# A change to a kernel

A Trainium2 kernel in raw Bass. Each change is traced through the code before it is run; then its result is given, and at the end why.

## The inputs

From the reference program:

~~~python
D_MODEL = 1024
BATCH = 1
SEQ = 256
DEPTH = 2
GRID_W = 64
CTX_LEN = 256
MIX_WIDTH = D_MODEL
A_WIDTH = MIX_WIDTH // 2
B_WIDTH = MIX_WIDTH - A_WIDTH
SHORT_CONV_W = 3
CONFORMER_CONV_W = 31
AB_IN = 3 * A_WIDTH + 2 * B_WIDTH
C_HEAD_DIM = 64
C_V_DIM = 2 * C_HEAD_DIM
C_HEADS = (MIX_WIDTH // 2) // C_V_DIM
C_QK = C_HEADS * 2 * C_HEAD_DIM
C_V = C_HEADS * C_V_DIM
HY_WIDTH = MIX_WIDTH - C_V
CD_IN = 2 * C_QK + C_V + 3 * HY_WIDTH
Q_BLOCK = 128
ROPE_THETA = 10000.0
HY_BANDS = 16
HY_EMB = 2 * HY_BANDS + 1
HY_ORDER = 64
HY_MIN_DECAY = math.log(1e-2) / 1.5
HY_MAX_DECAY = math.log(1e-2) / 0.3
N_EXPERTS = 16
EXPERT_FF = 1024
EC_CAPACITY = 2
NORM_EPS = 1e-6
SUBLN_EPS = 1e-5
NA_HEADS = 8
NA_HEAD_DIM = 64
NA_WIN_ROWS = 8
NA_WIN_COLS = 16
NA_QCOL_BLOCK = NA_WIN_COLS
NA_KCOL_BLOCK = 2 * NA_WIN_COLS
SW_HEADS = 8
SW_KV_HEADS = 2
SW_HEAD_DIM = 64
SW_WINDOW = 128
SW_BLOCK = 128
REL_BUCKETS = 32
REL_MAX_DIST = 128
D_FF = 2816
N_BRANCHES = 2
EPS = 1e-6
NEG = -1e30
def setup_inputs(seed=0):
    out = dict(first_inputs(seed))
    for name, value in second_inputs(seed + 1).items():
        if name != "x":
            out[name + "_2"] = value
    return out
def setup_inputs(seed=0):
    import zlib
    import numpy as np
    out = dict(_drawn_inputs(seed))
    spreads = {}
    factors = {'conv_b_bias': 7.278,
     'ln_b_g': 2.731,
     'ln_b_b': 8.0,
     'g_q': 4.969,
     'g_k': 5.701,
     'lam_q2': 8.0,
     'lam_k2': 6.277,
     'g_subln': 3.351,
     'hf_b1': 3.569,
     'hf_freq': 4.902,
     'hf_b2': 2.731,
     'mix_norm_2': 3.719,
     'b_gate_2': 8.0,
     'na_q_norm_2': 8.0,
     'na_k_norm_2': 8.0,
     'na_rpb_2': 4.141,
     'sw_q_norm_2': 8.0,
     'sw_k_norm_2': 8.0,
     'sw_sink_2': 8.0,
     't5_rel_table_2': 8.0}
    for name, (base, spread) in spreads.items():
        noise = np.random.default_rng([zlib.crc32(name.encode()), seed]).standard_normal(out[name].shape)
        drawn = base * np.exp(spread * noise) if base else spread * noise
        out[name] = jnp.asarray(drawn.astype(out[name].dtype))
    for name, factor in factors.items():
        out[name] = (out[name] * factor).astype(out[name].dtype)
    return out
~~~

## The kernel

This version passes the check below. Parts that the changes do not touch are left out, as marked.

~~~python
import math
from contextlib import contextmanager
import numpy as np
import concourse.bass as bass
from concourse import mybir
F32 = mybir.dt.float32
ACT = mybir.ActivationFunctionType
ALU = mybir.AluOpType
AX = mybir.AxisListType
ET = mybir.EngineType
P = 128
D = 1024
KB = D // P
T = 256
NS = 2
TT = T // P
# ... lines 17 to 19 left out
NE, CAP = 16, 32
# ... lines 21 to 33 left out
SLOTS, SLOT = 12, 2048
# ... lines 35 to 47 left out
LVEC, NLVEC = columns(("ffn1_norm", KB), ("mix_norm", KB), ("ffn2_norm", KB), ("b_gate", 2 * KB),
                      ("na_q_norm", 1), ("na_k_norm", 1), ("sw_q_norm", 1), ("sw_k_norm", 1))
KEPT, NKEPT = columns(("ident", P), ("ones", P), ("halves", P), ("rope_swap", P), ("slot_no", CAP))
# ... lines 51 to 71 left out
def pack_layer_vectors(a):
    lots = []
    for l in range(LAYERS):
        col = {n: blocks(a[n + "_2"][l]) for n in ("ffn1_norm", "mix_norm", "ffn2_norm", "b_gate")}
        col |= {n: twice(a[n + "_2"][l]) for n in ("na_q_norm", "na_k_norm", "sw_q_norm", "sw_k_norm")}
# ... lines 77 to 81 left out
def kept_constants():
    halves = np.kron(np.eye(2), np.ones((DH, DH)))
# ... lines 84 to 87 left out
    return np.concatenate([np.eye(P), np.ones((P, P)), halves, swap, slot_no], axis=1).astype(np.float32)
# ... lines 89 to 123 left out
class Count:
# ... lines 125 to 127 left out
    def step(self, ins, steps=1):
        ins.then_inc(self.sem, self.unit * steps)
        self.n += steps
        return self.here()
# ... lines 132 to 142 left out
class Queue:
# ... lines 144 to 149 left out
    def after(self, *marks, turn=None):
        for m in marks:
            if m is None:
                continue
            if isinstance(m, (list, tuple)):
                self.after(*m, turn=turn)
                continue
            if m.loop is None:
                v = m.value()
                if v == 0:
                    continue
                if self.past.get(m.count, 0) >= v or (m.count in self.past_turn):
                    continue
                self.past[m.count] = v
            elif turn is not None:
                v = m.value(turn)
            elif m.loop is self.loop:
                if self.past_turn.get(m.count, 0) >= m.n:
                    continue
                self.past_turn[m.count] = m.n
                v = m.value(self.turn)
            else:
                v = m.value(m.loop.turns - 1)
                if self.past.get(m.count, 0) >= v:
                    continue
                self.past[m.count] = v
            self.eng.wait_ge(m.count.sem, v)
    def done(self, ins):
        return self.count.step(ins)
    def last(self):
        return [c.here() for c in self.counts]
# ... lines 181 to 198 left out
def program(nc, a, out, known):
# ... lines 200 to 207 left out
    U = hold("normed", NS * KB * T)[:, :].rearrange("p (s k t) -> p s k t", s=NS, k=KB)
# ... lines 209 to 217 left out
    MAIN, SUB = 0, 1
    arena = hold("arena", ARENA)
    banks = [nc.alloc_psum_tensor(f"bank{b}", [P, 512], F32) for b in range(8)]
    bank_read = [None] * 8
# ... lines 222 to 227 left out
    ident, ones, halves = kept("ident"), kept("ones"), kept("halves")
    class Carve:
        def __init__(self, at=0, end=ARENA, mem=None):
            self.at, self.end, self.mem = at, end, arena[:, :] if mem is None else mem
        def __call__(self, *shape):
            n = math.prod(shape)
            self.at += n
            assert self.at <= self.end, (self.at, self.end)
            part = self.mem[:, self.at - n:self.at]
            if len(shape) == 1:
                return part
            names = "abcd"[:len(shape)]
            return part.rearrange(f"p ({' '.join(names)}) -> p {' '.join(names)}", **dict(zip(names, shape)))
    landed = [Count(nc, f"landed{s}", 16) for s in range(SLOTS)]
    chunks_read = Count(nc, "chunks_read")
    pe.counts.append(chunks_read)
    issued = [0]
    def fetch(src):
        slot, k = issued[0] % SLOTS, src.shape[0] // P
        issued[0] += 1
        if issued[0] > SLOTS:
            sp.after(Mark(chunks_read, issued[0] - SLOTS, chunks_read.loop))
        tile = ring[:, slot * SLOT:(slot + 1) * SLOT].rearrange("p (k n) -> p k n", k=k)
        return tile, landed[slot].step(nc.sync.dma_start(tile, src.rearrange("(k p) n -> p k n", p=P)))
    def meet():
        marks = [q.last() for q in (pe, act, dve)]
        for q in workers:
            q.after(marks)
    def mm(o, lhsT, rhs, start, stop):
        return nc.tensor.matmul(o, lhsT, rhs, start=start, stop=stop, skip_group_check=True)
# ... lines 258 to 260 left out
    def A(o, x, func, *marks, bias=None, scale=None, accum=None):
        act.after(*marks)
        kw = {}
        if bias is not None:
            kw["bias"] = bias
        if scale is not None:
            kw["scale"] = scale
        if accum is not None:
            kw["accum_out"] = accum
        return act.done(nc.scalar.activation(o, x, func, **kw))
# ... lines 271 to 273 left out
    def copy_v(o, x, *marks):
        dve.after(*marks)
        return dve.done(nc.vector.tensor_copy(o, x))
# ... lines 277 to 283 left out
        return dve.done(nc.vector.scalar_tensor_tensor(out=o, in0=x, scalar=s, in1=y, op0=op0, op1=op1))
# ... lines 285 to 289 left out
        return dve.done(nc.vector.tensor_reduce(o, x, AX.X, op, negate=negate))
# ... lines 291 to 296 left out
    def load(count, dst, src, q=act, after=()):
        q.after(*after)
        return count.step(q.eng.dma_start(dst, src))
# ... lines 300 to 303 left out
    carve = Carve(0, ARENA - NMIDDLE - 2048 - TT * 2 * T)
# ... lines 305 to 307 left out
    top = Carve(carve.end)
# ... lines 309 to 314 left out
    fill(eps_columns[:, MAIN:MAIN + 1], EPS)
    m_eps = fill(eps_columns[:, SUB:SUB + 1], SUB_EPS)
    m = fill(cond, 0.0)
    A(cond[:, :, 0], vec("c", 0, KB), ACT.Silu, m, m_vec)
    m_cond = A(cond[:, :, 1], vec("c_ctx", 0, KB), ACT.Silu)
# ... lines 320 to 323 left out
    def ada_steps(l, pair):
        bank = banks[ADA_BANK]
        pe.after(m_cond)
        pe.after(bank_read[ADA_BANK])
        for h in range(2):
            c0 = D * (2 * pair + h)
            for r in range(KB // 2):
                w, there = fetch(a["w_ada"][l, 2 * P * r:2 * P * (r + 1), c0:c0 + D])
                pe.after(there)
                for kk in range(2):
                    k = 2 * r + kk
                    for half in range(2):
                        j = 2 * h + half
                        ins = mm(bank[32 * j:32 * j + 32, :], cond[:, k, :],
                                 w[:, kk, 512 * half:512 * half + 512], k == 0, k == KB - 1)
                m = chunks_read.step(ins)
# ... lines 340 to 345 left out
        turned = ada_turned.rearrange("p (c j s) -> p c j s", c=4, j=4)
        m = bank_read[TURN_BANK] = copy_a(turned, banks[TURN_BANK][:, :].rearrange("p (c j m) -> p c j m", c=4, j=4)[:, :, :, 0:NS],
                                          pe.done(ins), turned_read[0])
        yield
        for j in range(4):
            sec, k = 2 * pair + j // 2, 4 * (j % 2)
            bias = vec("b_ada", (l * 6 + sec) * KB + k, 4).rearrange("p (k o) -> p k o", o=1).broadcast_to([P, 4, NS])
            done = VV(MOD[:, l, sec, k:k + 4, :], turned[:, :, j, :], bias, ALU.add, marks=[m, m_vec])
        turned_read[0] = done
        yield done
    def fold(l, n, m):
        g = vec("g_ffn" if n else "g_mix", l * KB, KB)
        for s in range(NS):
            m = STT(FOLD[:, l, n, :, s], MOD[:, l, 3 * n + 1, :, s], 1.0, g, ALU.add, ALU.mult, marks=[m])
        return m
# ... lines 361 to 376 stand in the diff
            for i, s in enumerate(streams):
                v = STT(U[:, s, k, :], H[:, s, k, :], FOLD[:, l, n, k, s:s + 1], rinv[:, i * T:i * T + T],
                        ALU.mult, ALU.mult, marks=[m])
                v = A(U[:, s, k, :], U[:, s, k, :], ACT.Identity, v, bias=MOD[:, l, 3 * n, k, s:s + 1])
            out.append(v)
        return out
    def columns_of(w, c0, n=SLOT // KB):
        return w[:, c0:c0 + n]
    sq, rinv, mean = carve(1024), carve(512), carve(512)
    GI, SG, CA = carve(512), carve(512), carve(512)
    PA, PB = carve(NS, T + 2), carve(NS, T + TAPS_B - 1)
    Z = carve(JB, NS * T)
    Y = carve(KB, NS * T)
    act.after(m_x, m_ctx)
    dve.after(m_x, m_ctx)
    pe.after(m_kept)
    m_rms = rms(5, (0, 1), sq, rinv)
    fold(0, 0, ada(0, 0))
    u_ready = modulated(0, 0, (0, 1), rinv, [m_rms, dve.last()])
# ... lines 396 to 414 left out
    def sine(o, x, m):
# ... lines 416 to 421 left out
        return A(o, x, ACT.Sin, m)
    def long_filter():
        freq = vec("hf_freq")[0:64, :]
        m = m_filter
        for w, rows, x, bias in ((fw1, 33, z, "hf_b1"), (fw2, 64, hid, "hf_b2")):
            pe.after(m, bank_read[5])
            m = pe.done(mm(banks[5][0:64, 0:T], w[0:rows, 0:64], x[0:rows, :], True, True))
# ... lines 429 to 433 left out
        for t in range(TT):
            pe.after(bank_read[5 + t])
            m = pe.done(mm(banks[5 + t][:, :], hid[0:64, t * P:t * P + P], fw3[0:64, :], True, True))
# ... lines 437 to 439 left out
        for f in range(4):
            b = 5 + f % 2
            pe.after(bank_read[b])
            for t in range(TT):
                ins = mm(banks[b][:, :], dft[:, t, f * P:f * P + P], htok[:, t, :], t == 0, t == TT - 1)
# ... lines 445 to 450 left out
    w_in = a["w_in_ab"][0]
    GROUP = {"gate_out": 0, "gate_in": 1, "val": 2, "glu_a": 3, "glu_g": 4}
    both = lambda x: x.rearrange("p (s t) -> p s t", s=NS)
    def tap(name, k, j):
        return vec(name, k * JB + j)
    for jp in range(JB // 2):
        w = {g: fetch(columns_of(w_in, AW * GROUP[g] + 256 * jp)) for g in ("gate_in", "val", "glu_g", "glu_a", "gate_out")}
        for jj in range(2):
            j, got = 2 * jp + jj, {}
            for b, (g, (tile, there)) in enumerate(w.items()):
                pe.after(there)
                pe.after(bank_read[b])
                for k in range(KB):
                    pe.after(u_ready[k])
                    ins = mm(both(banks[b][:, :]), tile[:, k, P * jj:P * jj + P], U[:, :, k, :], k == 0, k == KB - 1)
                got[g] = (chunks_read if jj else pe.count).step(ins)
                if g == "gate_in":
                    m_gi = bank_read[b] = copy_a(GI, banks[b][:, :], got[g], dve.last())
                elif g == "val":
                    m_pa = bank_read[b] = VV(PA[:, :, 1:T + 1], both(banks[b][:, :]), both(GI), ALU.mult,
                                             marks=[got[g], m_gi, m_pads, dve.last()])
                elif g == "glu_g":
                    m_sg = bank_read[b] = A(SG, banks[b][:, :], ACT.Sigmoid, got[g], dve.last())
# ... lines 474 to 476 left out
            next(filter_steps)
# ... lines 478 to 488 left out
    beside = ada_steps(1, 1)
    next(beside)
    pe.after(m_z)
    pe.after(bank_read[0])
    for j in range(JB):
        ins = mm(banks[0][:, :], ones, Z[:, j, :], j == 0, j == JB - 1)
    m_mean = bank_read[0] = TS(mean, banks[0][:, :], 1.0 / AW, ALU.mult, marks=[pe.done(ins)])
    read = [None, None]
    pe.after(bank_read[1])
    for j in range(JB):
        m = VV(Z[:, j, :], Z[:, j, :], mean, ALU.subtract, marks=[m_mean])
        pe.after(A(sq[:, 512 * (j % 2):512 * (j % 2) + 512], Z[:, j, :], ACT.Square, m, read[j % 2]))
        read[j % 2] = pe.done(mm(banks[1][:, :], ones, sq[:, 512 * (j % 2):512 * (j % 2) + 512], j == 0, j == JB - 1))
    bank_read[1], m = inverse_rms(rinv, banks[1][:, :], 1.0 / AW, MAIN, read[1])
    next(beside)
    for j in range(JB):
        v = VV(Z[:, j, :], Z[:, j, :], rinv, ALU.mult, marks=[m])
        m_y = A(Y[:, JB + j, :], Z[:, j, :], ACT.Silu, v, bias=vec("ln_b_b", j), scale=vec("ln_b_g", j))
    next(beside)
    def project_back(w, rhs, l, streams, m):
        pe.after(m)
        for c in range(KB // 2):
            tile, there = fetch(columns_of(w, 256 * c))
            pe.after(there)
            for half in range(2):
                n, b = 2 * c + half, 2 + (2 * c + half) % 4
                pe.after(bank_read[b])
                w_ = len(streams) * T
                for k in range(KB):
                    ins = mm(banks[b][:, 0:w_], tile[:, k, P * half:P * half + P], rhs[:, k, :], k == 0, k == KB - 1)
                m = (chunks_read if half else pe.count).step(ins)
                for i, s in enumerate(streams):
                    bank_read[b] = STT(H[:, s, n, :], banks[b][:, i * T:i * T + T], MOD[:, l, 2, n, s:s + 1],
                                       H[:, s, n, :], ALU.mult, ALU.add, marks=[m])
# ... lines 523 to 529 stand in the diff
        weights = [a["w_gate"], a["w_up"], a["w_down"]]
        def chunk(g, e, which, r):
# ... lines 532 to 537 stand in the diff
        OH = carve(2 * S, NE * CAP)
        OHW = carve(2 * S, NE * CAP)
        SW = carve(NE // EG, S * T)
        SG, HH, HT = carve(512), carve(512), carve(4, 2 * CAP * 2)
        AF, POS, tmp = carve(TT, S * NE), carve(TT, S * NE), carve(TT * S, NE)
        W0, W1, mask, cum = carve(T), carve(T), carve(T), carve(T)
# ... lines 544 to 552 stand in the diff
            for i, s in enumerate(streams):
                c = (t * S + i) * NE
                for k in range(KB):
                    pe.after(u_ready[k])
                    ins = mm(banks[0][:, c:c + NE], U[:, s, k, P * t:P * t + P],
                             vec("w_router", (l * KB + k) * NE, NE), k == 0, k == KB - 1)
        m = pe.done(ins)
        for i, s in enumerate(streams):
            for t in range(TT):
                for half in range(2):
                    b = 1 + (2 * t + half) % 4
                    pe.after(bank_read[b])
                    for c in range(4):
                        ins = turn_over(banks[b][:, P * c:P * c + P], U[:, s, 4 * half + c, P * t:P * t + P])
                    m_turn = bank_read[b] = copy_a(U2T[:, 2 * i + t, 512 * half:512 * half + 512], banks[b][:, :],
                                                   pe.done(ins), u_ready[-1])
        for step in beside[0:1]:
            step()
        logits = banks[0][:, 0:TT * S * NE].rearrange("p (a e) -> p a e", e=NE)
        af = AF.rearrange("p t (s e) -> p (t s) e", e=NE)
        wide = lambda x: x.rearrange("p (a o) -> p a o", o=1).broadcast_to([P, TT * S, NE])
        m = RED(mx, logits, ALU.max, marks=[m])
        m = bank_read[0] = VV(tmp, logits, wide(mx), ALU.subtract, marks=[m])
        m = A(tmp, tmp, ACT.Exp, m)
        m = RED(sm, tmp, ALU.add, marks=[m])
        m = RECIP(sm, sm, m)
        m_af = VV(af, tmp, wide(sm), ALU.mult, marks=[m])
        R = S * NE
# ... lines 581 to 583 left out
        m = bank_read[5] = copy_v(W0[0:R, :], banks[5][0:R, 0:T], pe.done(ins))
        for step in beside[1:2]:
            step()
# ... lines 587 to 601 left out
        m = bank_read[6] = copy_v(POS.rearrange("p t r -> p (t r)"), banks[6][:, 0:TT * R], pe.done(ins))
        for step in beside[2:]:
            step()
        slot_no = kept("slot_no").rearrange("p (o j) -> p o j", o=1).broadcast_to([P, NE, CAP])
        for i in range(S):
# ... lines 607 to 611 left out
        for g in range(NE // EG):
            b = 1 + g
            pe.after(bank_read[b])
            for i in range(S):
                for t in range(TT):
                    ins = turn_over(banks[b][:, (2 * i + t) * P:(2 * i + t + 1) * P], OHW[:, 2 * i + t, P * g:P * g + P], m_ohw)
            bank_read[b] = copy_a(SW[:, g, :], banks[b][:, 0:S * T], pe.done(ins))
        GATE, UP, TURN, DOWN, OUT = 0, 1, 3, 4, 5
        XE = U[:, 0].rearrange("p k (e m) -> p k e m", e=EG)
        fill(XE, 0.0, m_turn)
        swf = SW.rearrange("p g n -> p (g n)")
        with turns_of(nc, f"experts{l}", NE // EG, [*workers, sp],
                      [*(q.count for q in workers), chunks_read, *landed], known, made) as (loop, g):
            meet()
            m_xe = []
            for q, b in enumerate((2, 5, 6, 7)):
                for k in (2 * q, 2 * q + 1):
                    for i in range(S):
                        c = S * P * (k % 2) + P * i
                        for t in range(TT):
                            ins = mm(banks[b][:, c:c + P], U2T[:, 2 * i + t, P * k:P * k + P],
                                     OH[:, 2 * i + t, bass.ds(g * P, P)], t == 0, t == TT - 1)
                m = pe.done(ins)
                for k in (2 * q, 2 * q + 1):
                    got = banks[b][:, S * P * (k % 2):S * P * (k % 2) + S * P].rearrange("p (i e j) -> p i e j", i=S, e=EG)
                    to = XE[:, k].rearrange("p e (i j) -> p i e j", i=NS)[:, 0:S]
                    m_xe.append((copy_v if q % 2 else copy_a)(to, got, m))
            read = {b: m_xe for b in range(8)}
            for e in range(EG):
                for which, b in ((0, GATE), (1, UP)):
                    if e > 0:
                        pe.after(read[b])
                    for r in range(KB // 2):
                        w = chunk(g, e, which, r)
                        for kk in range(2):
                            k = 2 * r + kk
                            pe.after(m_xe[k])
                            for half in range(2):
                                ins = mm(banks[b][64 * half:64 * half + 64, :], XE[:, k, e, :],
                                         w[:, kk, 512 * half:512 * half + 512], k == 0, k == KB - 1)
                        m = chunks_read.step(ins)
                    if which == 0:
                        m_sg = read[b] = A(SG, banks[b][:, :], ACT.Silu, m, dve.last())
# ... lines 655 to 659 left out
                m_ht = read[TURN] = copy_v(HT.rearrange("p a b -> p (a b)"), banks[TURN][:, :], pe.done(ins))
                pe.after(m_ht, read[DOWN])
                for r in range(KB // 2):
                    w = chunk(g, e, 2, r)
                    for kk in range(2):
                        k = 2 * r + kk
                        half, c = divmod(k, 4)
                        for out_half in range(2):
                            ins = mm(banks[DOWN][64 * out_half:64 * out_half + 64, :], HT[:, c, 64 * half:64 * half + 64],
                                     w[:, kk, 512 * out_half:512 * out_half + 512], k == 0, k == KB - 1)
                    m = chunks_read.step(ins)
                for i in range(S):
                    for out_half, copy in ((0, copy_a), (1, copy_v)):
# ... lines 673 to 675 left out
                read[DOWN] = (act.last(), dve.last())
            pe.after(act.last(), dve.last())
            for n in range(KB):
                b = OUT + n % 3
                if n >= 3:
                    pe.after(read[b])
                for i in range(S):
                    ins = mm(banks[b][:, T * i:T * i + T], YG[:, i, P * n:P * n + P],
                             swf[:, bass.ds(g * (S * T) + T * i, T)], True, True)
                m = pe.done(ins)
                for i, s in enumerate(streams):
                    read[b] = STT(H[:, s, n, :], banks[b][:, T * i:T * i + T], MOD[:, l, 5, n, s:s + 1], H[:, s, n, :],
                                  ALU.mult, ALU.add, marks=[m])
        issued[0] = chunks_read.n
# ... lines 690 to 696 stand in the diff
    V = carve(NS * TT, HEADS * P)
    at_var = carve.at
    var = carve(3072)
    reuse = Carve(at_var, at_var + 3072)
    Y, PT = reuse(KB, T), reuse(2 * TT, TT * P)
    PROD, GO = carve(JB, T), carve(JB, T)
    UT = carve(TT, AW)
    sq = carve(1024)
    rinv = carve(512)
    pad, gated = carve(2, T + 2), UT[:, 0, :]
    t1, t2 = sq[:, 0:512], sq[:, 512:1024]
    head_stats, lam, gq8, gsub = carve(2, 16), carve(4), carve(1), carve(1)
    u_ready = modulated(1, 0, (0, 1), rinv, rms(7, (0, 1), sq, rinv))
    ctx_u = U[:, 1].rearrange("p k t -> p (k t)")
    ctx_h = H[:, 1].rearrange("p k t -> p (k t)")
    exps = [x.rearrange("p (b n) -> p b n", b=4) for x in (ctx_u, U[:, 0].rearrange("p k t -> p (k t)"))]
    UF = ctx_h.rearrange("p (b n) -> p b n", b=4)
    w_in = a["w_in_cd"][0]
# ... lines 715 to 719 left out
    m = pe.done(mm(banks[6][:, 0:2], ones, lam[:, 0:2], True, True))
    m = bank_read[6] = A(lam[:, 2:4], banks[6][:, 0:2], ACT.Exp, m)
    m_lam = STT(lam[:, 0:1], lam[:, 2:3], LAM_INIT, lam[:, 3:4], ALU.add, ALU.subtract, marks=[m])
    def rope(x, b, tmp, m):
        pe.after(bank_read[b])
        pe.after(m)
        m = pe.done(mm(banks[b][:, 0:T], kept("rope_swap"), x, True, True))
        m = bank_read[b] = VV(tmp, banks[b][:, 0:T], SIN, ALU.mult, marks=[m, m_middle, dve.last()])
        m2 = VV(x, x, COS, ALU.mult, marks=[pe.last()])
        return VV(x, x, tmp, ALU.add, marks=[m, m2])
# ... lines 730 to 737 left out
    def norm_heads(x, h, b, n, at, gain, m):
        flat, inv, b2 = sq[:, 512 * (h % 2):512 * (h % 2) + n], var[:, at:at + n], 4 + h % 2
        m = bank_read[b] = A(flat, banks[b][:, 0:n], ACT.Square, m, pe.last())
        pe.after(bank_read[b2], m)
        m = pe.done(mm(banks[b2][:, 0:n], halves, flat, True, True))
        bank_read[b2], m = inverse_rms(inv, banks[b2][:, 0:n], 1.0 / DH, MAIN, m)
        m = STT(x, x, gain, inv, ALU.mult, ALU.mult, marks=[m, m_gq])
        to_rope.append(lambda: roped.append(rope(x[:, 0:T], 6 + h % 2, rinv[:, T * (h % 2):T * (h % 2) + T], m)))
    def project_heads(c0, dst, var_at, rhs, n, gain):
        for c in range(2):
            tile, there = fetch(columns_of(w_in, c0 + 256 * c))
            pe.after(there)
            for half in range(2):
                h = b = 2 * c + half
                pe.after(bank_read[b])
                for k in range(KB):
                    pe.after(u_ready[k])
                    ins = mm(banks[b][:, 0:n], tile[:, k, P * half:P * half + P], rhs(k), k == 0, k == KB - 1)
                m = (chunks_read if half else pe.count).step(ins)
# ... lines 757 to 760 left out
    project_heads(512, K, 1024, lambda k: U[:, :, k, :], 512, vec("g_k"))
    tiles = [fetch(columns_of(w_in, 1024 + 256 * c)) for c in range(2)]
    for s in range(NS):
        for t in range(TT):
            b = 6 + t
            pe.after(bank_read[b])
            for c, (tile, there) in enumerate(tiles):
                pe.after(there)
                for k in range(KB):
                    ins = mm(banks[b][:, 256 * c:256 * c + 256], U[:, s, k, P * t:P * t + P], tile[:, k, :],
                             k == 0, k == KB - 1)
            m_v = chunks_read.step(ins, 2) if (s, t) == (NS - 1, TT - 1) else pe.done(ins)
            m_vcopy = bank_read[b] = copy_v(V[:, 2 * s + t, :], banks[b][:, :], m_v)
            catch_up()
    project_heads(0, Q, 0, lambda k: U[:, 0, k, :], T, gq8)
    def short_conv(c):
        for n, (first, dst) in enumerate(((512, PROD), (1024, None), (0, GO))):
            tile, there = fetch(columns_of(w_in, 1536 + first + 256 * c))
# ... lines 779 to 781 left out
            for half in range(2):
                for k in range(KB):
                    ins = mm(banks[b][:, T * half:T * half + T], tile[:, k, P * half:P * half + P], U[:, 0, k, :],
                             k == 0, k == KB - 1)
            m = chunks_read.step(ins)
            m = bank_read[b] = copy_a(pad[:, :, 1:T + 1], banks[b][:, :].rearrange("p (c t) -> p c t", c=2), m, dve.last())
# ... lines 788 to 796 left out
    fill(pad, 0.0, act.last())
    m_pad = dve.last()
# ... lines 799 to 803 left out
    def scores(h, e_free):
# ... lines 805 to 807 left out
        for b in range(4):
            pe.after(bank_read[b])
            got.append(pe.done(mm(banks[b][:, :], Q[64 * (b % 2):64 * (b % 2) + 64, h, P * (b // 2):P * (b // 2) + P],
                                  K[64 * (b % 2):64 * (b % 2) + 64, h, :], True, True)))
        for b in range(4):
            m = RED(stat[:, b, 0:1], banks[b][:, :], ALU.max, marks=[got[b], e_free], negate=True)
            m = bank_read[b] = A(E[:, b, :], banks[b][:, :], ACT.Exp, m, bias=stat[:, b, 0:1], accum=stat[:, b, 1:2])
# ... lines 815 to 822 left out
    def values(h, m):
# ... lines 824 to 833 left out
        for kb in range(4):
            ins = mm(banks[5][:, 0:T], V[:, kb, P * h:P * h + P], PT[:, kb, :], kb == 0, kb == 3)
        got = pe.done(ins)
        m = A(Y[:, h, :], banks[5][:, 0:T], ACT.Square, got)
        pe.after(m)
        m = pe.done(mm(banks[5][:, T:2 * T], ones, Y[:, h, :], True, True))
        _, m = inverse_rms(Y[:, h, :], banks[5][:, T:2 * T], 1.0 / P, SUB, m)
        bank_read[5] = STT(Y[:, h, :], banks[5][:, 0:T], gsub, Y[:, h, :], ALU.mult, ALU.mult, marks=[m, m_gsub])
        return turned
    def spectrum(m):
# ... lines 844 to 850 left out
        for f in range(4):
            b = 6 + f % 2
            pe.after(bank_read[b])
            for t in range(TT):
                ins = mm(banks[b][:, :], dft[:, t, P * f:P * f + P], UT[:, t, :], t == 0, t == TT - 1)
            m = bank_read[b] = copy_v(UF[:, f, :], banks[b][:, :], pe.done(ins))
# ... lines 857 to 865 left out
    def back_in_time(m):
        pe.after(m, m_middle)
        for blk in range(JB):
            b = 6 + blk % 2
            pe.after(bank_read[b])
            for f in range(4):
                ins = mm(banks[b][:, 0:T], UF[:, f, P * blk:P * blk + P], idft[:, f, :], f == 0, f == 3)
# ... lines 873 to 876 left out
    p0 = scores(0, pe.last())
    m_prod = short_conv(1)
    p1 = scores(1, pe.last())
# ... lines 880 to 886 left out
    attention_done = [q.last() for q in (pe, act, dve)]
    values(3, p3)
    carve = Carve()
# ... lines 890 to 895 left out
    by_the_way = Carve(0, KB * T, ctx_u)
# ... lines 897 to 901 left out
            load(in_late, hot, a["late"][:, 1024:1536], pool),
            load(in_late, table[0:32, :], a["t5_rel_table_2"], pool)][-1]
    project_back(a["w_out_cd"][0], Y, 1, (0,), [m_hy, dve.last()])
    pe.after(bank_read[0])
    pe.after(late)
    m = pe.done(mm(banks[0][0:SW_H, :], table[0:32, :], hot[0:32, :], True, True))
    m = bank_read[0] = copy_a(dist[0:SW_H, :], banks[0][0:SW_H, :], m)
    scratch = nc.dram_tensor("distance_bias", (SW_H, 2 * T), F32, kind="Internal").ap()
    m = load(out_dist, scratch, dist[0:SW_H, :], pool, [m])
    for t in range(TT):
        pairs = bass.AP(tensor=scratch.tensor, offset=P - P * t, ap=[[1, P], [2 * T, SW_H], [1, T]])
        m_pairs = load(in_bias, SW_BIAS[:, :, t, :], pairs, pool, [m])
    for t in range(TT):
        pool.after(m_pairs)
# ... lines 916 to 922 stand in the diff
    OUT2 = U[:, 1]
    merged = H[:, 1]
    free_g = Carve(0, 2 * KB * T, GATES.rearrange("p n t -> p (n t)"))
    var, rinv = free_g(13, T), free_g(T)
    sg = [GATES.rearrange("p n t -> p (n t)")[:, 512 * n:512 * n + 512] for n in range(2)]
    heads = Carve(0, FB * T, HID.rearrange("p n t -> p (n t)"))
    QA, KA, QS, KS, KSX = heads(4, T), heads(4, T), heads(4, T), heads(T), heads(T)
    VA, VS = heads(TT, 512), heads(TT, P)
    sq = spare[:, 0:1024]
    SC = [spare[:, 512 * n:512 * n + 512].rearrange("p (t k) -> p t k", t=TT) for n in range(2)]
    PT = [spare[:, 1024 + 512 * n:1536 + 512 * n].rearrange("p (k q) -> p k q", k=TT) for n in range(2)]
    g8 = small[:, 0:2]
    stats = small[:, 16:16 + 16 * 8]
    in_bias_na = counted("in_na_bias")
    def now(name, i=0):
        c = LVEC[name][0] + i
        return cur[:, c:c + 1]
# ... lines 940 to 948 left out
        return x.rearrange("p (n q) -> p n q", q=P)[:, :, ::-1]
    with turns_of(nc, "layers", LAYERS, [*workers, sp],
                  [*(q.count for q in workers), chunks_read, *landed, in_bias_na], known, made) as (loop, l):
        meet()
        first = issued[0]
        read = {b: None for b in range(8)}
        def chunk(w, rows, cols):
            tile, there = fetch(w[l, rows, cols])
            pe.after(there)
            return tile
        def wide(w, c):
            return chunk(w, slice(0, D), slice(256 * c, 256 * c + 256))
        h_ready = [None] * KB
        m = copy_v(cur[:, :], lvec_mem[:, bass.ds(l * NLVEC, NLVEC)], m_layers)
# ... lines 963 to 976 stand in the diff
            pe.after(read[b])
            for half in range(halves_):
                for k in range(KB):
                    pe.after(ready[k])
# ... lines 981 to 989 stand in the diff
                m = project(wide(gate, c), b, ready)
                m_s = read[b] = A(sg[c % 2], banks[b][:, :], ACT.Silu, m, dve.last())
                m = project(wide(up, c), 2 + b, ready)
                m_h = read[2 + b] = VV(HID[:, 2 * c:2 * c + 2, :].rearrange("p n t -> p (n t)"), banks[2 + b][:, :],
                                       sg[c % 2], ALU.mult, marks=[m, m_s])
            pe.after(*(read[b] for b in range(4, 8)))
            for c in range(FB // 2):
                w = chunk(down, slice(256 * c, 256 * c + 256), slice(0, D))
                pe.after(m_h)
                for kk in range(2):
                    k = 2 * c + kk
                    for n in range(KB):
                        ins = mm(banks[4 + n // 2][:, T * (n % 2):T * (n % 2) + T], w[:, kk, P * n:P * n + P],
                                 HID[:, k, :], k == 0 and n % 2 == 0, k == FB - 1)
                m = chunks_read.step(ins, 1 + (idle if c == FB // 2 - 1 else 0))
            for p in range(KB // 2):
                h_ready[2 * p] = h_ready[2 * p + 1] = read[4 + p] = STT(h0[:, 2 * p:2 * p + 2, :], banks[4 + p][:, :].rearrange("p (n t) -> p n t", n=2), 0.5,
                                  h0[:, 2 * p:2 * p + 2, :], ALU.mult, ALU.add, marks=[m])
            return returned
        def na_bias():
            m_rpb = load_na_bias(l)
            for t in range(TT):
                pool.after(m_rpb, late)
                m = pool.done(nc.gpsimd.tensor_tensor(
# ... lines 1014 to 1022 stand in the diff
            to, got = sq[:, 512 * slot:512 * slot + w], banks[b][:, 0:w]
            if queries:
                to, got = reversed_queries(to), got.rearrange("p (n q) -> p n q", q=P)
            m = read[b] = A(to, got, ACT.Square, m, pe.last())
            pe.after(m, read[6])
            m = pe.done(mm(banks[6][:, 0:w], halves, sq[:, 512 * slot:512 * slot + w], True, True))
            inv = var[:, v:v + n, :].rearrange("p n t -> p (n t)")
            read[6], m = inverse_rms(inv, banks[6][:, 0:w], 1.0 / DH, MAIN, m)
            return STT(dst, dst, gain, inv, ALU.mult, ALU.mult, marks=[m, m_g8])
        flip = [0]
        def next_bank():
            flip[0] ^= 1
            return 4 + flip[0]
        w_in = a["w_in_2"]
        def heads_in(dst, v, first_chunk, gain, queries=False):
            nonlocal later
            for c in range(2):
                b = next_bank()
                m = project(wide(w_in, first_chunk + c), b, ready)
                if later:
                    later()
                to, got = dst[:, 2 * c:2 * c + 2, :].rearrange("p n t -> p (n t)"), banks[b][:, :]
                if queries:
                    to, got = reversed_queries(to), got.rearrange("p (n q) -> p n q", q=P)
                m = read[b] = copy_v(to, got, m)
                part = dst[:, 2 * c:2 * c + 2, :].rearrange("p n t -> p (n t)")
# ... lines 1049 to 1054 stand in the diff
            pe.after(read[b])
            for c in range(2):
                for k in range(KB):
# ... lines 1058 to 1081 stand in the diff
            if half == 0:
                gate_tile[0] = wide(w_in, 9 + c)
            b = next_bank()
            pe.after(read[b])
            for k in range(KB):
                ins = mm(banks[b][:, 0:T], gate_tile[0][:, k, P * half:P * half + P], U[:, 0, k, :], k == 0, k == KB - 1)
            m = (chunks_read if half else pe.count).step(ins)
            read[b] = A(GATES[:, n, :], banks[b][:, 0:T], ACT.Sigmoid, m, m_normed, bias=now("b_gate", n))
        m_normed = copy_v(KSX[0:DH, :], KS[DH:P, :], m_ks)
        m_normed = copy_v(KSX[DH:P, :], KS[0:DH, :], m_ks)
        NA, SW = 0, 1
        work = [(kind, h) for kind in (NA, SW) for h in range(NA_H)]
        probs_read = [None, None]
        def scores(n):
            kind, h = work[n]
            p0, blk, b, i = DH * (h % 2), h // 2, n % 2, n % 2
            q = (QS if kind else QA)[p0:p0 + DH, blk, :]
            if kind:
                k = (KS if (h // 4) == h % 2 else KSX)[p0:p0 + DH, :]
# ... lines 1101 to 1103 left out
            for t in range(TT):
                ins = mm(banks[b][:, T * t:T * t + T], q[:, P * t:P * t + P], k, True, True)
            m = pe.done(ins)
            bias = (SW_BIAS if kind else NA_BIAS)[:, h]
            m = read[b] = VV(SC[i], banks[b][:, :].rearrange("p (t k) -> p t k", t=TT), bias, ALU.add,
                             marks=[m, m_na_bias, m_sw_bias, probs_read[i]])
# ... lines 1110 to 1112 left out
            if kind:
                m = TS(top, top, -1.0, ALU.mult, small[:, 2 + h:3 + h], ALU.max, marks=[m, m_sink])
                m = TS(top, top, -1.0, ALU.mult, marks=[m])
                A(extra, top, ACT.Exp, m, bias=small[:, 2 + h:3 + h])
            for t in range(TT):
                m_e = A(SC[i][:, t, :], SC[i][:, t, :], ACT.Exp, m, bias=top[:, t:t + 1], accum=total[:, t:t + 1])
# ... lines 1119 to 1134 left out
        def values(n, m):
            kind, h = work[n]
            p0, blk, i = DH * (h % 2), h // 2, n % 2
            pe.after(m, read[3], m_va, m_vs)
            for k in range(TT):
                v = VS[:, k, DH * (h // 4):DH * (h // 4) + DH] if kind else VA[:, k, DH * h:DH * h + DH]
                ins = mm(banks[3][p0:p0 + DH, 0:T], v, PT[i][:, k, :], k == 0, k == TT - 1)
# ... lines 1142 to 1154 left out
        m_attn = act.last()
# ... lines 1156 to 1160 left out
        for p in range(KB // 2):
            c, off = divmod(p, 2)
            got = []
            for branch in range(2):
                b = 2 * (p % 2) + branch
                pe.after(read[b])
                for half in range(2):
                    for k in range(4):
                        ins = mm(banks[b][:, T * half:T * half + T],
                                 tiles[2 * branch + c][:, k, 256 * off + P * half:256 * off + P * half + P],
                                 OUT2[:, 4 * branch + k, :], k == 0, k == 3)
                got.append(chunks_read.step(ins, 4) if (p, branch) == (KB // 2 - 1, 1) else pe.done(ins))
            for branch in range(2):
                b = 2 * (p % 2) + branch
                g = GATES[:, KB * branch + 2 * p:KB * branch + 2 * p + 2, :].rearrange("p n t -> p (n t)")
                m = read[b] = VV(t1[branch], banks[b][:, :], g, ALU.mult, marks=[got[branch], m_attn, dve.last()])
            m = VV(merged[:, 2 * p:2 * p + 2, :].rearrange("p n t -> p (n t)"), t1[0], t1[1], ALU.add, marks=[m])
        pe.after(m)
        for c in range(KB // 2):
            tile, b = wide(a["w_out_2"], c), c % 4
            pe.after(read[b])
            for half in range(2):
                for k in range(KB):
                    ins = mm(banks[b][:, T * half:T * half + T], tile[:, k, P * half:P * half + P], merged[:, k, :],
                             k == 0, k == KB - 1)
            m = chunks_read.step(ins)
# ... lines 1187 to 1195 stand in the diff
    sp.after([q.last() for q in workers], m_layers)
    sent.step(nc.sync.dma_start(out.rearrange("(k p) t -> p k t", p=P), h0))
    sp.after(Mark(sent, sent.n))
    return made
_WEIGHTS = ["w_ada", "w_in_ab", "w_out_ab", "w_in_cd", "w_out_cd", "w_gate", "w_up", "w_down", "hf_w1", "hf_w2",
            "hf_w3", "sw_sink_2", "t5_rel_table_2", "na_rpb_2", "ffn1_w_gate_2", "ffn1_w_up_2", "ffn1_w_down_2",
            "w_in_2", "w_branch_na_2", "w_branch_sw_2", "w_out_2", "ffn2_w_gate_2", "ffn2_w_up_2", "ffn2_w_down_2"]
def lay_out(inputs):
    given = {n: np.asarray(v) for n, v in inputs.items()}
    out = {n: np.ascontiguousarray(given[n]) for n in _WEIGHTS}
    out["x_t"] = np.ascontiguousarray(given["x"][0].T)
    out["ctx_t"] = np.ascontiguousarray(given["ctx"][0].T)
    out["vectors"] = pack_vectors(given)
    out["layer_vectors"] = pack_layer_vectors(given)
# ... lines 1210 to 1212 left out
def kernel(**inputs):
# ... lines 1214 to 1216 left out
    def build(known):
# ... lines 1218 to 1220 left out
        out = nc.dram_tensor("out", (D, T), F32, kind="ExternalOutput").ap()
# ... lines 1222 to 1226 left out
~~~

## The check

Each version is built for the chip and then run in the instruction-level simulator with its race detector on. The run must end, and the outputs must be finite and agree with the reference within bounds. A version can fail by a data race, a semaphore race, a deadlock, NaN or inf, wrong values, a read of memory that it has not written, or a refusal by the build. The simulator fills memory that was never written with NaN and refuses most reads of bytes that still belong to an earlier tile.

## Change 1, to the kernel above

~~~diff
--- before.py
+++ after.py
@@ -361,16 +361,20 @@
     def inverse_rms(o, total, scale, eps, m):
         read = A(o, total, ACT.Sqrt, m, m_eps, bias=eps_columns[:, eps:eps + 1], scale=scale)
         return read, RECIP(o, o, read)
-    def rms(b, streams, sq, rinv):
+    def sum_squares(b, streams, sq, ready=None):
         w, lo, read = len(streams) * T, streams[0], [None, None]
         pe.after(bank_read[b])
         for k in range(KB):
             part = sq[:, 512 * (k % 2):512 * (k % 2) + w]
             pe.after(A(part.rearrange("p (s t) -> p s t", t=T), H[:, lo:lo + len(streams), k, :], ACT.Square,
-                       read[k % 2]))
+                       read[k % 2], ready and ready[k]))
             read[k % 2] = pe.done(mm(banks[b][:, 0:w], ones, part, k == 0, k == KB - 1))
-        bank_read[b], m = inverse_rms(rinv[:, 0:w], banks[b][:, 0:w], 1.0 / D, MAIN, read[(KB - 1) % 2])
+        return read[1]
+    def inverse_root(b, w, rinv, m):
+        bank_read[b], m = inverse_rms(rinv[:, 0:w], banks[b][:, 0:w], 1.0 / D, MAIN, m)
         return m
+    def rms(b, streams, sq, rinv):
+        return inverse_root(b, len(streams) * T, rinv, sum_squares(b, streams, sq))
     def modulated(l, n, streams, rinv, m):
         out = []
         for k in range(KB):
@@ -523,7 +527,7 @@
     fold(0, 1, ada_done[0, 2])
     fold(1, 0, ada_done[1, 0])
     project_back(a["w_out_ab"][0], Y, 0, (0, 1), m_y)
-    def moe(l, streams, beside=()):
+    def moe(l, streams, sq, beside=()):
         S = len(streams)
         lo = streams[0]
         assert 3 * D * D == SLOTS * P * SLOT
@@ -532,6 +536,8 @@
             w, there = fetch(weights[which][l, g * EG + e, 2 * P * r:2 * P * (r + 1), :])
             pe.after(there)
             return w
+        dve_last = dve.last()
+        m_sum = sum_squares(7, streams, sq, [dve_last] * KB)
         meet()
         carve = Carve(ADA_END, BLOCK1_END)
         U2T = carve(2 * S, D)
@@ -544,9 +550,8 @@
         m8, ones_row = carve(8), carve(T)
         mx, sm = carve(TT * S), carve(TT * S)
         YG = OHW[:, 0:2 * S, :].rearrange("p (s h) n -> p s (h n)", s=S)
-        sq = Carve(0, 1024, U2T.rearrange("p a b -> p (a b)")[:, 0:1024])(1024)
         rinv = HT.rearrange("p a b -> p (a b)")
-        u_ready = modulated(l, 1, streams, rinv, rms(7, streams, sq, rinv))
+        u_ready = modulated(l, 1, streams, rinv, inverse_root(7, S * T, rinv, m_sum))
         fill(ones_row, 1.0)
         pe.after(bank_read[0])
         for t in range(TT):
@@ -690,7 +695,7 @@
         for b in range(8):
             bank_read[b] = [act.last(), dve.last()]
     last_ada = ada_steps(1, 2)
-    moe(0, (0, 1), beside=(lambda: next(last_ada), lambda: next(last_ada), lambda: fold(1, 1, next(last_ada))))
+    moe(0, (0, 1), sq, beside=(lambda: next(last_ada), lambda: next(last_ada), lambda: fold(1, 1, next(last_ada))))
     meet()
     carve = Carve(0, BLOCK1_END)
     Q, K = carve(HEADS, T), carve(HEADS, NS * T)
@@ -916,7 +921,7 @@
         m_sw_bias = pool.done(nc.gpsimd.tensor_tensor(
             SW_BIAS[:, :, t, :], SW_BIAS[:, :, t, :],
             sw_mask[:, t, :].rearrange("p (o k) -> p o k", o=1).broadcast_to([P, SW_H, T]), ALU.add))
-    moe(1, (0,))
+    moe(1, (0,), sq)
     meet()
     h0 = H[:, 0]
     spare = H[:, 1].rearrange("p k t -> p (k t)")
@@ -963,14 +968,8 @@
         m_sink = copy_v(small[:, 2:2 + SW_H], sink_mem[:, bass.ds(l * SW_H, SW_H)])
         m = TS(g8[:, 0:1], now("na_q_norm"), DH ** -0.5, ALU.mult, marks=[m])
         m_g8 = TS(g8[:, 1:2], now("sw_q_norm"), DH ** -0.5, ALU.mult)
-        def normed(name, b):
-            rd = [None, None]
-            pe.after(read[b])
-            for k in range(KB):
-                part = sq[:, 512 * (k % 2):512 * (k % 2) + T]
-                pe.after(A(part, h0[:, k, :], ACT.Square, rd[k % 2], h_ready[k]))
-                rd[k % 2] = pe.done(mm(banks[b][:, 0:T], ones, part, k == 0, k == KB - 1))
-            read[b], m = inverse_rms(rinv, banks[b][:, 0:T], 1.0 / D, MAIN, rd[1])
+        def normed(name, m_sum):
+            m = inverse_root(7, T, rinv, m_sum)
             return [STT(U[:, 0, k, :], h0[:, k, :], now(name, k), rinv, ALU.mult, ALU.mult, marks=[m])
                     for k in range(KB)]
         def project(tile, b, ready, halves_=2):
@@ -981,9 +980,9 @@
                     ins = mm(banks[b][:, T * half:T * half + T], tile[:, k, P * half:P * half + P], U[:, 0, k, :],
                              k == 0, k == KB - 1)
             return (chunks_read if halves_ == 2 else pe.count).step(ins)
-        def ffn(n, idle=0, beside=lambda: None):
+        def ffn(n, m_sum, idle=0, beside=lambda: None):
             gate, up, down = (a[f"ffn{n}_w_{x}_2"] for x in ("gate", "up", "down"))
-            ready = normed(f"ffn{n}_norm", 7)
+            ready = normed(f"ffn{n}_norm", m_sum)
             returned = beside()
             for c in range(FB // 2):
                 b = c % 2
@@ -1014,9 +1013,11 @@
                     NA_BIAS[:, :, t, :], NA_BIAS[:, :, t, :],
                     NA_MASK[:, t, :].rearrange("p (o k) -> p o k", o=1).broadcast_to([P, NA_H, T]), ALU.add))
             return m
-        m_na_bias = ffn(1, beside=na_bias)
+        bank_read[7] = None
+        m_na_bias = ffn(1, sum_squares(7, (0,), sq), beside=na_bias)
+        m_sum = sum_squares(7, (0,), sq, h_ready)
         meet()
-        ready = normed("mix_norm", 7)
+        ready = normed("mix_norm", m_sum)
         n_var, later, m_v2 = 0, None, None
         def head_norms(b, n, v, m, slot, dst, gain, queries=False):
             w = T * n
@@ -1049,6 +1050,20 @@
                 later = lambda b=b, c=c, m=m, part=part: head_norms(b, 2, v + 2 * c, m, flip[0], part, gain, queries)
         heads_in(QA, 0, 0, g8[:, 0:1], True)
         heads_in(KA, 4, 2, now("na_k_norm"))
+        heads_in(QS, 8, 6, g8[:, 1:2], True)
+        tile = wide(w_in, 8)
+        b = next_bank()
+        m = project(tile, b, ready, 1)
+        later()
+        m = copy_v(KS, banks[b][:, 0:T], m)
+        later = lambda b=b, m=m, slot=flip[0]: head_norms(b, 1, 12, m, slot, KS, now("sw_k_norm"))
+        b = 3
+        pe.after(read[b])
+        for t in range(TT):
+            for k in range(KB):
+                ins = mm(banks[b][:, P * t:P * t + P], U[:, 0, k, P * t:P * t + P], tile[:, k, P:2 * P], k == 0, k == KB - 1)
+        m = chunks_read.step(ins)
+        m_vs = read[b] = copy_v(VS.rearrange("p t n -> p (t n)"), banks[b][:, 0:T], m)
         tiles = [wide(w_in, 4), wide(w_in, 5)]
         for t in range(TT):
             b = next_bank()
@@ -1058,24 +1073,9 @@
                     ins = mm(banks[b][:, 256 * c:256 * c + 256], U[:, 0, k, P * t:P * t + P], tiles[c][:, k, :],
                              k == 0, k == KB - 1)
             m = chunks_read.step(ins, 2) if t == TT - 1 else pe.done(ins)
-            if later:
-                later()
-                later = None
+            if t == 0:
+                m_ks = later()
             m_va = read[b] = copy_v(VA[:, t, :], banks[b][:, :], m)
-        heads_in(QS, 8, 6, g8[:, 1:2], True)
-        tile = wide(w_in, 8)
-        b = next_bank()
-        m = project(tile, b, ready, 1)
-        later()
-        m = copy_v(KS, banks[b][:, 0:T], m)
-        m_ks = head_norms(b, 1, 12, m, flip[0], KS, now("sw_k_norm"))
-        b = next_bank()
-        pe.after(read[b])
-        for t in range(TT):
-            for k in range(KB):
-                ins = mm(banks[b][:, P * t:P * t + P], U[:, 0, k, P * t:P * t + P], tile[:, k, P:2 * P], k == 0, k == KB - 1)
-        m = chunks_read.step(ins)
-        m_vs = read[b] = copy_v(VS.rearrange("p t n -> p (t n)"), banks[b][:, 0:T], m)
         gate_tile = [None]
         def gates(n):
             c, half = divmod(n, 2)
@@ -1187,9 +1187,10 @@
             h_ready[2 * c] = h_ready[2 * c + 1] = read[b] = VV(
                          h0[:, 2 * c:2 * c + 2, :].rearrange("p n t -> p (n t)"),
                          h0[:, 2 * c:2 * c + 2, :].rearrange("p n t -> p (n t)"), banks[b][:, :], ALU.add, marks=[m])
+        m_sum = sum_squares(7, (0,), QA.rearrange("p n t -> p (n t)"), h_ready)
         meet()
         idle = -(issued[0] + 3 * FB // 2 - first) % SLOTS
-        ffn(2, idle)
+        ffn(2, m_sum, idle)
         issued[0] += idle
     issued[0] = chunks_read.n
     sent = counted("sent")
~~~

### Trace

1. Hunks in diff order.
 - `rms` is split into `sum_squares` (squares into `sq`, ones-matmuls into `banks[b]`, guarded by `bank_read[b]`) and `inverse_root` (sets `bank_read[b]`).
 - `moe` gains `sq`; it sums into bank 7 before `meet()`, and the `sq` cut from `U2T` goes.
 - Both `moe` calls pass the current block's `sq`.
 - In the layer loop, `normed` loses its own sum and its `pe.after(read[b])`; it calls `inverse_root(7, T, rinv, m_sum)`.
 - `ffn` takes `m_sum`.
 - `bank_read[7] = None`, then `sum_squares` calls before `ffn(1)` and, with `h_ready`, before the mid `meet()`.
 - QS, KS and VS projections move ahead of VA; VS moves to bank 3; the KS norm is deferred through `later`.
 - A third `sum_squares` uses QA as scratch, ahead of `ffn(2)`.

2. `sum_squares` on its own. KB is 8, so k runs 0..7 and parts alternate 0, 1. `return read[1]` is the mark of the k=7 matmul, the same as the old `read[(KB - 1) % 2]`. `ready and ready[k]` gives None when `ready` is None, and `after` skips None; lists recurse. The helper computes the same sum.

3. `moe(0)`. Does ACT read H before `project_back` has finished it? `dve_last = dve.last()` is handed to every square, so all earlier STT writes to H are done. Does the first write of `sq` cross an older PE read? The layer-norm matmuls that read `sq` end at `read[1]`, on which ACT waited in `inverse_rms(rinv, banks[1]...)`. Bank 7 is guarded by `bank_read[7]`. After the sums, `meet()` waits on PE, ACT and DVE before the new carve can write over `sq`. `rinv` (HT) is first written after that `meet()`. Closed.

4. `moe(1)`. Here `sq` is the block-2 `carve(1024)`. Its halves are also `t1`, `t2` and the `flat` of `norm_heads`. DVE users are closed by `dve_last`; the PE reads of `flat` are closed by the ACT Sqrt that waited on each of them. Could the pool queue's loads have landed in it? The carves of lines 890 to 895 are left out, so this cannot be fully settled; the printed `by_the_way` carve is in `ctx_u`, not the arena. Nothing printed shows an overlap.

5. Layer loop, first sum. `meet()` opens the turn; then `bank_read[7] = None` and `sum_squares(7, (0,), sq)` run. With None there is no PE wait, but `meet()` has put PE behind every earlier ACT and DVE access. `inverse_root` then sets `bank_read[7]` to the ACT Sqrt that reads bank 7. `read[7]`, in the loop's own dictionary, stays None, because `normed` no longer writes `read`.

6. `ffn(1)` down projection: `pe.after(*(read[b] for b in range(4, 8)))` now gets None for bank 7. Is the Sqrt's read of bank 7 ordered before the down matmuls? The gate projection waits on `ready[k]`, an STT after RECIP after that Sqrt, so PE is behind it transitively. This one closes.

7. End of `ffn(1)`. For p = 0..3: `h_ready[2 * p] = h_ready[2 * p + 1] = read[4 + p] = STT(h0[...], banks[4 + p]...)`. So p=0 reads bank 4, p=1 bank 5, p=2 bank 6 and p=3 bank 7. The last stores its mark in `read[7]` and `h_ready[6]`, `h_ready[7]`. `bank_read[7]` is not touched: it still holds the Sqrt of step 5.

8. Next line: `m_sum = sum_squares(7, (0,), sq, h_ready)`, before `meet()`. Its guard is `pe.after(bank_read[b])` with b=7: the old Sqrt, long done. Is there another wait that puts the first matmul behind the p=3 STT?
 - k=0: the Square waits on `read[0]` = None and `h_ready[0]`, the p=0 STT. PE waits on that Square and then issues `mm(banks[7][:, 0:256], ones, part, True, False)`.
 - Neither mark reaches the p=3 STT. PE's own earlier waits are all on accesses before the down matmuls. `na_bias` issues nothing on PE, so it adds none.
 - k=6 is the first trip whose Square waits on `h_ready[6]`, the p=3 STT. By then six matmuls into bank 7 may have gone.

9. The timing by the Trainium skill's page on VectorE: a PSUM-source op costs about (120 + FD)/0.96 ns, so each 512-wide STT takes about 660 ns. After p=0, DVE has p=1 and p=2 before p=3 starts, some 1.3 µs. A 256-wide ACT Square is well below that. So the k=0 matmul overwrites columns 0..255 of bank 7, the down-projection output for block 6, before the p=3 STT has read it. The two touch the same bytes and no semaphore orders them. The Trainium skill's PSUM page says that a TensorE write and a VectorE read in one bank and quadrant at once are a collision, and asks for a semaphore guard by bank. The old code had `pe.after(read[b])` with `read[7]`, plus a `meet()` in front; both are gone for this access.

10. Remaining places, briefly.
 - QS/KS/VS: VS uses bank 3 with `read[3]` None since the opening `meet()`, and `values` later waits on `read[3]`. The KS bank is the one VA's t=1 takes; `later()` runs at t=0 and sets `read[b]` to the ACT Square, which follows the DVE copy, before t=1's `pe.after(read[b])`. Fetch order 8, 4, 5 matches the order of the `chunks_read` steps (1, then 2).
 - Third sum: QA is 4·256 = 1024 wide, enough. Its `h_ready` marks come from STTs behind the output projection, thus behind the score matmuls that read QA. Bank 7 was last read by the mix Sqrt, held in `bank_read[7]`. HID aliases QA, but the `meet()` before `ffn(2)` separates them.

11. Weighing. The build has no printed reason to refuse the kernel, and the semaphore counts stay consistent. The bank-7 conflict of steps 7 to 9 occurs in the first layer turn on every schedule: a PE write unordered with a DVE read of the same PSUM. Wrong values would follow from it, but the race detector meets the access pair first. The forecast is a data race on bank 7.

Verdict before the run: it fails with a data race (chance of passing: 4 in 100).

### Result

The version failed with a data race.

~~~text
PsumBankConflict: PSUM bank conflict (core 0): PE WRITE(bank7) and the earlier DVE READ(bank7) both use PSUM bank 7, partitions 0-31, and nothing orders them: the earlier instruction is DVE instruction #784 and engine PE is only synchronized with DVE instructions through #781.
Prior Instruction I-6189 : DVE TensorScalarPtr out=[dt.float32@sb_hidden_set+1536:[[4096, 128], [1, 512]]] in=[dt.float32@bank7_set:[[512, 128], [1, 512]], 0.5, dt.float32@sb_hidden_set+1536:[[4096, 128], [1, 512]]] op0=AluOpType.mult reverse0=False op1=AluOpType.add reverse1=False apply_transpose=False is_tensor_scalar_addr=False is_scalar_tensor_tensor=True is_tensor_tensor_scan=False negate_second_output=False  update:S[dve_done]++1
Current Instruction I-6197 :  PE Matmult wait:S[act_done]>=R[PE_tmp_6194] out=[dt.float32@bank7_set:[[512, 128], [1, 256]]] in=[dt.float32@sb_hidden_set+2048:[[4096, 128], [1, 256]], dt.float32@sb_kept_set+128:[[544, 128], [1, 128]]] start_tensor_calc=True stop_tensor_calc=False tile_size=(128, 128) tile_position=(0, 0)  update:S[pe_done]++1
~~~

## Trying a fix

Steps 7 and 8 found it: I-6189 (DVE #784) is the p=3 STT reading bank 7, I-6197 is the second sum's k=0 matmul, and PE is synchronized only through DVE #781. The repair must hand `read[7]` to that sum's `bank_read[7]` guard.

~~~diff
--- before.py
+++ after.py
@@ -1016,4 +1016,5 @@
         bank_read[7] = None
         m_na_bias = ffn(1, sum_squares(7, (0,), sq), beside=na_bias)
+        bank_read[7] = read[7]
         m_sum = sum_squares(7, (0,), sq, h_ready)
         meet()
~~~

PE now waits for the p=3 STT before the first matmul of the second sum, so bank 7 is read out first. The STT needs only down matmuls already issued, so no deadlock arises, and no count or space changes. The third sum waits on `h_ready[0]`, behind attention. The remaining risk is a hidden fault in the reordered projections or in left-out users of bank 7. Chance of passing: 88 in 100.

The patched version passed the check.

The pass confirms that waiting on the p=3 STT closes the conflict; the patched version was not run on a chip. It cures the fault but gives up an overlap: the early matmuls of the second sum no longer run beside the later residual updates.

"The repair must hand `read[7]`" is too strong: summing in a bank of 0 to 3, read out before the down matmuls, with `normed` passing that bank to `inverse_root`, is by the printed lines another place to mend.

## Why change 1 failed

The rule is that a PSUM bank may be overwritten, in the same 32-partition quadrant, only behind its latest reader on every other engine. Where no other wait gives that order, a guard is only as good as the record it consults. `ffn` records its readers in `read`, while `sum_squares` consults `bank_read`.

Before the change, `normed` kept to `read` and stood after `meet()`. A chip is exposed to the fault too: the Trainium skill's PSUM page says the hardware does not arbitrate such accesses, and the matmul can also overwrite block 6 before it is read (not run).

The trace in hindsight. The forecast was right, by the right cause: steps 7 and 8 decided it. Step 9's claim that the matmul comes before the p=3 read is a timing estimate that the message does not confirm: it reports that nothing orders the two and names the DVE read as the earlier.

Step 10 has two false remarks. "`read[3]` None since the opening `meet()`" is wrong: `ffn(1)` sets `read[2 + b]`, so `read[3]` holds the product of an odd c, c=9 being the last with FB at 22; the wait is still met. "Its `h_ready` marks come from STTs" is wrong: they come from a `VV` add; the order claimed stands.

Step 4, and step 10's last reader of bank 7, rested on left-out lines. The patched version leaves both places as they were and passed, so the check met no conflict there.

To carry over. When a helper that guards a PSUM bank through one record of last readers is reused where another record is kept, and is moved ahead of a barrier, check at each call that its record names the bank's latest reader, or that another wait already puts the write behind that reader.
